# A change to a kernel

A Trainium2 kernel in Tile. Each change is traced through the code before it is run; then its result is given, and at the end why.

## The inputs

From the reference program:

~~~python
D_MODEL = 1024
BATCH = 1
SEQ = 2048
DEPTH = 1
HEAD_DIM = 64
N_ATTN_HEADS = 12
ATTN_WIDTH = N_ATTN_HEADS * HEAD_DIM
N_FOURIER_GROUPS = 4
FOURIER_GROUP_DIM = 64
FOURIER_WIDTH = N_FOURIER_GROUPS * FOURIER_GROUP_DIM
MIX_WIDTH = ATTN_WIDTH + FOURIER_WIDTH
IN_PROJ_WIDTH = 3 * ATTN_WIDTH + FOURIER_WIDTH
DILATED_PATTERNS = ((128, 1), (512, 4), (2048, 16))
N_REL_BUCKETS = 32
REL_MAX_DISTANCE = 1024
D_FF = 2816
CONV_WIDTH = 3
EPS = 1e-6
NEG_INF = -1e30
kernel_name = "hymba_dilated_fnet_convglu_block"
_first_inputs = setup_inputs
_narrow_inputs = setup_inputs
~~~

The reference program's inputs, by name, type and shape:

~~~text
x: float32 [1, 2048, 1024]
norm_mix_gain: float32 [1, 1024]
w_in: float32 [1, 1024, 2560]
attn_out_gain: float32 [1, 768]
rel_bias_table: float32 [32, 12]
fourier_w: float32 [1, 4, 64, 64]
fourier_b: float32 [1, 4, 64]
fourier_out_gain: float32 [1, 256]
w_out: float32 [1, 1024, 1024]
norm_ffn_gain: float32 [1, 1024]
w_gate: float32 [1, 1024, 2816]
w_val: float32 [1, 1024, 2816]
conv_w: float32 [1, 3, 2816]
conv_b: float32 [1, 2816]
w_down: float32 [1, 2816, 1024]
final_norm_gain: float32 [1024]
~~~

## The kernel

This version passes the check below. Parts that the changes do not touch are left out, as marked.

~~~python
import math
from contextlib import ExitStack
import numpy as np
import concourse.bass as bass
import concourse.tile as tile
import concourse.bass_isa as bass_isa
from concourse import mybir
F32 = mybir.dt.float32
F16 = mybir.dt.float16
BF16 = mybir.dt.bfloat16
I32 = mybir.dt.int32
AF = mybir.ActivationFunctionType
OP = mybir.AluOpType
# ... lines 14 to 16 left out
S = 2048
D = 1024
NH = 12
HD = 64
NP = NH // 2
KT = D // 128
AW = NH * HD
FW = 256
DFF = 2816
NF = DFF // 128
EPS = 1e-6
NEG = -1e30
IN_W = 3 * AW + FW
VW = 2 * (HD + 1)
RW = HD + 2
# ... lines 32 to 34 left out
def _shape_constants():
    import jax.numpy as jnp
    nb, max_exact, far = 16, 8, 1024
# ... lines 38 to 40 left out
    for b, (_, d) in enumerate(BRANCHES):
# ... lines 42 to 58 left out
    hi = tw.astype(np.float16)
# ... lines 60 to 74 left out
def sub(ap, off, dims):
    return bass.AP(tensor=ap.tensor, offset=ap.offset + off, ap=dims)
class Block:
    def __init__(self, tc, io, dbg=None, pairs=NP, stop=None):
        self.tc, self.nc, self.io = tc, tc.nc, io
        self.dbg = dbg or {}
        self.pairs = pairs
# ... lines 82 to 95 left out
    def split(self, hi, lo, src, scale):
        nc = self.nc
        nc.scalar.activation(hi, src, AF.Copy, scale=scale)
        nc.vector.scalar_tensor_tensor(lo, src, scale, hi, op0=OP.mult, op1=OP.subtract)
    def split_w(self, hi, lo, src, scale):
        nc = self.nc
        nc.vector.tensor_scalar(src, src, scale, None, op0=OP.mult)
        nc.scalar.activation(hi, src, AF.Copy)
        nc.gpsimd.tensor_tensor(lo, src, hi, op=OP.subtract)
    def rstd(self, ss, dim, name, unit2=None):
# ... lines 106 to 108 left out
        if unit2 is None:
# ... lines 110 to 123 left out
    def rsqrt(self, r, v, name):
# ... lines 125 to 130 left out
        for _ in range(3):
            tt(t, r, r, op=OP.mult)
            tt(t, t, v, op=OP.mult)
            nc.vector.scalar_tensor_tensor(r, t, 1.5, r, op0=OP.add, op1=OP.mult)
    def mm3(self, out, lh, ll, rh, rl, first, last):
        t = self.nc.tensor
        t.matmul(out, lh, rh, start=first, stop=False)
# ... lines 138 to 144 stand in the diff
            ec = ctx.enter_context
            self.const = ec(tc.tile_pool(name="const", bufs=1))
            self.dram = ec(tc.tile_pool(name="dram", bufs=1, space=DRAM))
            with self.pool("smK", 1) as self.small:
                self.consts()
            self.attn_d = self.dram.tile([S, AW], F32, name="attn_d")
            self.four_d = self.dram.tile([S, FW], F32, name="four_d")
            self.x2_d = self.dram.tile([S, D], F32, name="x2_d")
            with ExitStack() as mid:
                ec = mid.enter_context
                self.wst = ec(self.pool("wst", 2))
                with self.pool("smA", 3) as self.small:
                    self.mixer()
                if self.stop in ("attn", "mixer"):
                    nc.sync.dma_start(self.out_ap, self.attn_d[:, :self.pairs * 128] if self.stop == "attn" else self.four_d)
                    self.wp.release()
                    return
                self.small = ec(self.pool("smB", 3))
                self.A0 = ec(self.pool("ga", 1)).tile([128, 7, 2, 4, 128], F16, name="A0")
                self.h2T = ec(self.pool("h2", 1)).tile([128, 2, KT, S], F16, name="h2T")
                self.out_proj()
                if self.stop == "x2":
                    nc.sync.dma_start(self.out_ap, self.x2_d)
# ... lines 168 to 171 left out
    def pool(self, name, bufs, space=None, **kw):
        if space is None:
            return self.tc.tile_pool(name=name, bufs=bufs, reuse_waits="tile", **kw)
        return self.tc.tile_pool(name=name, bufs=bufs, space=space, reuse_waits="tile", **kw)
    def consts(self):
        nc, io, c = self.nc, self.io, self.const
        self.eye = c.tile([128, 128], F32, name="eye")
        nc.sync.dma_start(self.eye, io["c_eye"])
        rp = self.tc.alloc_tile_pool(name="rows", bufs=1, side="right", reuse_waits="tile")
        rows = rp.tile([128, 128], F32, name="rows")
        nc.vector.memset(rows, 0.0)
        for r0, n, key, off in ((R_MIX, 8, "norm_mix_gain", 0), (R_ATT, 6, "attn_out_gain", 0),
                                (R_FOU, 2, "fourier_out_gain", 0), (R_FFN, 8, "norm_ffn_gain", 0),
                                (R_CW, 3 * NF, "conv_w", 0), (R_CB, NF, "conv_b", 0)):
            nc.scalar.dma_start(rows[r0:r0 + n], sub(io[key], off, [[128, n], [1, 128]]))
# ... lines 187 to 191 left out
        rp.release()
        vec = self.vec
        gm = c.tile([128, 4], F32, name="gm")
        for j, (a, b) in enumerate(((R_MIX, R_ATT), (R_ATT, R_FOU), (R_FOU, R_FFN), (R_FFN, R_CW))):
# ... lines 196 to 208 left out
    def load_w(self, src, col, width, row_w, kts, tag, up=13, split_pool=None, name=None):
        nc = self.nc
        st = self.wst.tile([128, kts, width], F32, name="wst_" + tag)
        nc.sync.dma_start(st, sub(src, col, [[row_w, 128], [128 * row_w, kts], [1, width]]))
        am = self.small.tile([128, 1], F32, name="am_" + tag)
        nc.vector.tensor_reduce(am, st.rearrange("p k n -> p (k n)"), axis=AX, op=OP.max, apply_absolute_value=True)
        s, inv = self.pow2(am, up, "w" + tag)
        w = split_pool.tile([128, 2, kts, width], F16, name=name or "w_" + tag)
        self.split_w(w[:, 0], w[:, 1], st, s[:, 0:1])
        return w, inv
    def to_T(self, rows_of, dst, kt0, kts, gcol, mk, n_t0, n_t):
        nc = self.nc
        for k in range(kts):
            t = mk()
            for j in range(n_t):
                nc.tensor.transpose(t[:, j * 128:(j + 1) * 128], rows_of[j][:, k * 128:(k + 1) * 128], self.eye)
            sl = slice(n_t0 * 128, (n_t0 + n_t) * 128)
            self.split(dst[:, 0, kt0 + k, sl], dst[:, 1, kt0 + k, sl], t[:, :n_t * 128],
                       self.gs[:, gcol + k:gcol + k + 1])
# ... lines 228 to 233 stand in the diff
            hT = tc.alloc_tile_pool(name="hT", bufs=1, side="right", reuse_waits="tile")
            self.hT = hT.tile([128, 2, KT, S], F16, name="hT")
            self.qkp = ec(self.pool("qkp", 1))
            with self.pool("pv", 1) as pv, self.pool("fu", 1) as fu, self.pool("psS", 1, PSUM) as self.ps:
                self.mm_bufs, self.fu = 8, fu
                wv = self.load_w(io["w_in"], 2 * AW, 256, IN_W, KT, "v", split_pool=pv)
                with self.pool("xr", 1, side="right") as xr:
                    self.x_chunk(xr, 0)
                    wf, finv = self.load_w(io["w_in"], 3 * AW, FW, IN_W, KT, "v", split_pool=xr, name="wf")
                    self.finv = self.const.tile([128, 1], F32, name="finv")
# ... lines 244 to 249 stand in the diff
                            self.x_chunk(xr, c)
                            self.values(pv, wv, 0, range(2 * c, 2 * c + 2))
# ... lines 252 to 258 stand in the diff
                with self.pool("fg", 1, side="right") as fg:
                    v1 = self.v_units(pv, 1)
                    self.fourier(fg, uT, self.finv, v1)
                    for u in v1:
                        u()
# ... lines 264 to 292 stand in the diff
        nc, io, c = self.nc, self.io, self.const
        if True:
            hot = bv.tile([32, 1152], F32, name="hot")
            nc.scalar.dma_start(hot, io["c_hot"])
            tab = bv.tile([32, NH], F32, name="tab")
            nc.scalar.dma_start(tab, io["rel_bias_table"])
            mk = bv.tile([NH, 1152], F32, name="mk")
            nc.scalar.dma_start(mk, sub(io["c_mask"], 0, [[0, NH], [1, 1152]]))
            out = bv.tile([NH, 1152], F32, name="bvo")
            for j in range(3):
                t = self.mmtile()
                sl = slice(j * 384, (j + 1) * 384)
                nc.tensor.matmul(t[:NH, :384], tab, hot[:, sl], start=True, stop=True)
                nc.vector.tensor_tensor(out[:, sl], t[:NH, :384], mk[:, sl], op=OP.add)
# ... lines 307 to 310 left out
            self.spread_bias(0)
    def spread_bias(self, p):
        if p < self.pairs:
            self.dma(self.bias_d[p], sub(self.bias_1, p * 6 * 384, [[0, 128], [1, 6 * 384]]))
    def x_chunk(self, xr, c):
        nc, io = self.nc, self.io
        rows = []
        for j in range(4):
            r0 = (4 * c + j) * 128
            x = xr.tile([128, D], F32, name="x", bufs=5)
            nc.sync.dma_start(x, sub(io["x"], r0 * D, [[D, 128], [1, D]]))
            sq = xr.tile([128, D], BF16, name="sq", bufs=1)
            ss = self.small.tile([128, 1], F32, name="xss")
            nc.scalar.activation(sq, x, AF.Square, accum_out=ss)
            r = self.rstd(ss, D, "xr")
            nc.vector.tensor_scalar(x, x, r, None, op0=OP.mult)
            rows.append(x)
        self.to_T(rows, self.hT, 0, KT, R_MIX, self.mmtile, 4 * c, 4)
    def v_units(self, pv, j):
        wv = self.load_w(self.io["w_in"], 2 * AW + 256 * j, 256, IN_W, KT, "v", split_pool=pv)
        for t2 in range(S // 256):
            yield lambda t2=t2: self.values(pv, wv, j, range(t2, t2 + 1))
    def values(self, pv, wv, j, t2s):
        nc, io, hT = self.nc, self.io, self.hT
# ... lines 335 to 339 left out
        for t2 in t2s:
            o = self.mmtile()
            for a in range(2):
                tok = slice((2 * t2 + a) * 128, (2 * t2 + a + 1) * 128)
                for k in range(KT):
                    self.mm3(o[:, a * 256:(a + 1) * 256], hT[:, 0, k, tok], hT[:, 1, k, tok],
                             w[:, 0, k], w[:, 1, k], k == 0, k == KT - 1)
            v = pv.tile([128, 2, 4, VW], F16, name="vrow", bufs=2)
            nc.gpsimd.memset(v[:, :, :, HD:HD + 1], 1.0)
            nc.gpsimd.memset(v[:, :, :, VW - 1:VW], 0.0)
            for a in range(2):
                oa = o[:, a * 256:(a + 1) * 256].rearrange("p (h d) -> p h d", d=HD)
                self.split(v[:, a, :, 0:HD], v[:, a, :, HD + 1:VW - 1], oa, 2.0 ** -19)
# ... lines 353 to 370 stand in the diff
        nc.vector.tensor_scalar(t, t, self.ginv[:, 0:1], 2.0 ** 38 / 8, op0=OP.mult, op1=OP.mult)
# ... lines 372 to 461 stand in the diff
                R = at.tile([128, 4, 2, RW], F32, name="R0", bufs=7)
                groups = []
                for g in range(2):
# ... lines 465 to 475 stand in the diff
                groups = []
                for g in range(2):
                    tiles = [(4, rho, 2 * g), (4, rho, 2 * g + 1 if g == 0 else "edge")]
                    groups += [(tiles, h, 2 * g, g == 1 and h == 1) for h in range(2)]
                yield R, groups, lambda R=R, rho=rho: self.rows_dma(R, self.acc_d[1], p * S * 2 * RW, 2 * RW, 4, rho,
                                                                    0, slice(0, 3), 3, out=True)
        else:
            for g in range(4):
                R = at.tile([128, 4, 2, RW], F32, name="R", bufs=3)
                tiles = [(16, 4 * g + j, None) for j in range(4)]
# ... lines 486 to 501 stand in the diff
            st, fin = self.pipe.pop(0)
            if st:
# ... lines 504 to 530 stand in the diff
        w = w or row
        L = S // d
        parts = [(slice(0, 128), full, [[d * row, 128], [128 * d * row, full.stop - full.start], [1, w]],
                  (64 + 128 * m0) * d + r)]
        if edge is not None:
            e = slice(edge, edge + 1)
            parts += [(slice(0, 64), e, [[d * row, 64], [1, w]], r),
                      (slice(64, 128), e, [[d * row, 64], [1, w]], (L - 64) * d + r)]
        for pp, tt, dims, tok in parts:
            v = R[pp, tt]
            v = v.rearrange("p t h r -> p t (h r)") if len(dims) == 3 else v.rearrange("p t h r -> p (t h r)")
            m = sub(dst, base + tok * row, dims)
            if out:
# ... lines 544 to 550 stand in the diff
        nk = L // 128
        hs = slice(h * 64, h * 64 + 64)
        def seq(r, j0, n):
            return slice(r + j0 * d, r + (j0 + n - 1) * d + 1, d)
        plan, o = [], 0
        for (_, r, m) in tiles:
            if m is None:
                plan.append((o, 128, 0, [(slice(0, 128), seq(r, 0, 128), seq(r, 0, 128), [r])]))
                o += 128
            elif m == "edge":
                plan.append((o, 128, 64,
                             [(slice(0, 64), seq(r, 0, 64), seq(r, 0, 128), [r * nk]),
                              (slice(64, 128), seq(r, L - 64, 64), seq(r, L - 128, 128), [r * nk + nk - 1])]))
                o += 128
            else:
                plan.append((o, 256, 0,
                             [(slice(0, 128), seq(r, 64 + 128 * m, 128), seq(r, 128 * m, 256),
# ... lines 568 to 574 stand in the diff
            for (o, wd, _, pieces) in plan:
                for (pp, qs, ks, _) in pieces:
                    nc.tensor.matmul(s_ps[pp, o:o + wd], Tq[:, h, qs], Kd[:, h, ks], start=True, stop=False)
                    nc.tensor.matmul(s_ps[pp, o:o + wd], Tq[hs, h, qs], Kl[hs, ks], start=False, stop=True)
            s_sb = at.tile([128, 512], F32, name="s_sb", bufs=4)
            for j, (o, wd, bc, _) in enumerate(plan):
                nm = R[:, t0 + j, h, RW - 1:RW]
                nc.vector.tensor_tensor_reduce(s_sb[:, o:o + wd], s_ps[:, o:o + wd], bias[:, h, bc:bc + wd],
                                               alpha[:, 1:2], 3.0e38, OP.add, OP.min, nm)
            keep["p"] = s_sb
        def expo():
            s_sb = keep["p"]
            for j, (o, wd, _, _) in enumerate(plan):
                nm = R[:, t0 + j, h, RW - 1:RW]
                nc.scalar.activation(s_sb[:, o:o + wd], s_sb[:, o:o + wd], AF.Exp, scale=-1.0, bias=nm)
        def turn():
            pt = ps.tile([128, 512], F32, name="pt", bufs=2)
            for o in range(0, tot, 128):
                nc.tensor.transpose(pt[:, o:o + 128], keep["p"][:, o:o + 128], self.eye)
            pT = at.tile([128, 2, 512], F16, name="pT", bufs=2)
            nc.scalar.activation(pT[:, 0, :tot], pt[:, :tot], AF.Copy, scale=2.0 ** 14)
            keep["pt"], keep["pT"] = pt, pT
        def rest():
            pt, pT = keep["pt"], keep["pT"]
            nc.vector.scalar_tensor_tensor(pT[:, 1, :tot], pt[:, :tot], 2.0 ** 14, pT[:, 0, :tot],
                                           op0=OP.mult, op1=OP.subtract)
        def sums():
            pT = keep["pT"]
            for j0 in range(0, len(plan), 2):
                av = ps.tile([128, 512], F32, name="av", bufs=2)
                for j in range(2):
                    o, wd, _, pieces = plan[j0 + j]
                    a = j * (HD + 1)
                    for (pp, _, _, blocks) in pieces:
                        for i, n in enumerate(blocks):
                            c = slice(o + i * 128 + pp.start, o + i * 128 + pp.stop)
                            d = av[pp, a:a + HD + 1]
                            self.mm3(d, pT[:, 0, c], pT[:, 1, c], vb[:, n, h, :HD + 1], vb[:, n, h, HD + 1:],
                                     i == 0, i == len(blocks) - 1)
                nc.scalar.activation(R[:, t0 + j0:t0 + j0 + 2, h, :HD + 1],
                                     av[:, :2 * (HD + 1)].rearrange("p (j v) -> p j v", j=2), AF.Copy)
        return scores, expo, turn, rest, sums
    def merge(self, p, q4, Rs, eng):
        nc, at, sm = self.nc, self.at, self.small
        V = [R.rearrange("p t h r -> p (t h) r") for R in Rs]
        nm = [v[:, :, RW - 1] for v in V]
        mn = sm.tile([128, 8], F32, name="mn")
        nc.vector.tensor_tensor(mn, nm[0], nm[1], op=OP.min)
        nc.vector.tensor_tensor(mn, mn, nm[2], op=OP.min)
        e = sm.tile([128, 3, 8], F32, name="mg_e")
        for i in range(3):
            nc.vector.tensor_tensor(e[:, i], mn, nm[i], op=OP.subtract)
        nc.scalar.activation(e, e, AF.Exp)
        el = sm.tile([128, 3, 8], F32, name="mg_l")
        for i in range(3):
            nc.vector.tensor_tensor(el[:, i], e[:, i], V[i][:, :, HD], op=OP.mult)
        nc.vector.tensor_tensor(el[:, 0], el[:, 0], el[:, 1], op=OP.add)
        nc.vector.tensor_tensor(el[:, 0], el[:, 0], el[:, 2], op=OP.add)
        rc = sm.tile([128, 8], F32, name="mg_r")
        nc.vector.reciprocal(rc, el[:, 0])
        nc.vector.tensor_scalar(rc, rc, self.v_inv[p // 2], None, op0=OP.mult)
        nc.vector.tensor_tensor(e, e, rc[:, None, :].to_broadcast([128, 3, 8]), op=OP.mult)
        m = at.tile([128, 8, HD], F32, name="mo", bufs=2)
        for i in range(3):
            dst = m if i == 0 else V[i][:, :, :HD]
# ... lines 640 to 647 stand in the diff
            o = self.mmtile()
            for k in range(KT):
                js = slice(j * 128, (j + 1) * 128)
                self.mm3(o, wf[:, 0, k, js], wf[:, 1, k, js], self.hT[:, 0, k, sl], self.hT[:, 1, k, sl],
                         k == 0, k == KT - 1)
            self.split(uT[j][:, 0, sl], uT[j][:, 1, sl], o, 2.0 ** -19)
    def channel_map(self, xr):
        nc, io, sm = self.nc, self.io, self.small
# ... lines 656 to 659 left out
        for g in range(4):
            q = slice((g % 2) * 64, (g % 2) * 64 + 64)
            nc.sync.dma_start(wb[q, g // 2, q], sub(io["fourier_w"], g * 4096, [[64, 64], [1, 64]]))
        cwf = xr.tile([128, 2, 2, 128], F32, name="cwf")
        for j in range(2):
            o = self.mmtile()
# ... lines 666 to 671 left out
        cw = self.fu.tile([128, 2, 2, 2, 128], F16, name="cw")
# ... lines 673 to 675 left out
    def fourier(self, fp, uT, inv, fill):
        nc, io, sm = self.nc, self.io, self.small
# ... lines 678 to 683 left out
        nc.vector.tensor_scalar(self.kap[:, 1:2], self.kap[:, 1:2], math.sqrt(S * 64.0), None, op0=OP.mult)
        nc.vector.tensor_scalar(kp, kp, 1.0 / math.sqrt(S * 64.0), None, op0=OP.mult)
        nc.vector.tensor_tensor(self.kap[:, 2:3], kp, kp, op=OP.mult)
        G = fp.tile([128, 16, 256], F32, name="G")
        X = [G[:, r] for r in range(9)]
        Y = [None] + [G[:, 8 + r] for r in range(1, 8)]
        def residue(r, n):
            tw = fp.tile([128, 2, 2, 128], F16, name="tw", bufs=2)
            nc.scalar.dma_start(tw, io["c_dft"][:, r])
            o = self.mmtile()
            ov = o.rearrange("p (k j n) -> p k j n", k=2, j=2)
            tok = slice(r, S - 15 + r, 16)
            for j in range(2):
                self.mm3(ov[:, :, j], uT[j][:, 0, tok], uT[j][:, 1, tok], cw[:, 0, j], cw[:, 1, j], True, True)
            z = fp.tile([128, 2, 768], F16, name="z", bufs=2)
            self.split(z[:, 0, 256:], z[:, 1, 256:], o, 2.0 ** -20)
            nc.vector.tensor_scalar(z[:, :, :256], z[:, :, 512:], -1.0, None, op0=OP.mult)
            g = self.mmtile()
            self.mm3(g[:, :n], tw[:, 0, 0], tw[:, 0, 1], z[:, 0, 256:256 + n], z[:, 1, 256:256 + n], True, False)
            self.mm3(g[:, :n], tw[:, 1, 0], tw[:, 1, 1], z[:, 0, :n], z[:, 1, :n], False, True)
            return g
        A, B = OP.add, OP.subtract
        tt = nc.vector.tensor_tensor
        for r in range(8):
            u = next(fill, None)
# ... lines 709 to 721 left out
    def dft16(self, fp, X, Y):
        nc, io = self.nc, self.io
# ... lines 724 to 744 left out
        def put(s1, u, v, op):
            o = fp.tile([128, 256], F32, name="fo", bufs=2)
            tt(o, u, v, op=op)
            nc.sync.dma_start(sub(self.four_d, s1 * 128 * FW, [[FW, 128], [1, FW]]), o)
# ... lines 749 to 756 left out
        put(0, E[0], e, A)
        put(8, E[0], e, B)
# ... lines 759 to 795 left out
    def out_weights(self, fp):
        nc, io, sm = self.nc, self.io, self.small
        self.wo_d = self.dram.tile([128, 2, KT, D], F16, name="wo_d")
        self.wo_c = self.const.tile([128, 2], F32, name="wo_c")
        for n in range(2):
            st, am = [], sm.tile([128, 2], F32, name="am_o")
            for i in range(2):
                t = self.wst.tile([128, KT, 256], F32, name="wst_v")
                nc.sync.dma_start(t, sub(io["w_out"], n * 512 + i * 256, [[D, 128], [128 * D, KT], [1, 256]]))
                nc.vector.tensor_reduce(am[:, i:i + 1], t.rearrange("p k n -> p (k n)"), axis=AX, op=OP.max,
                                        apply_absolute_value=True)
                st.append(t)
# ... lines 808 to 810 left out
            for i in range(2):
                w = fp.tile([128, 2, KT, 256], F16, name="wo_s")
                self.split_w(w[:, 0], w[:, 1], st[i], s[:, 0:1])
                for x in range(2):
                    nc.sync.dma_start(self.wo_d[:, x, :, n * 512 + i * 256:n * 512 + (i + 1) * 256], w[:, x])
    def fourier_out(self):
# ... lines 817 to 823 stand in the diff
            if i == 0:
                stat[g] = sm.tile([128, 8], F32, name="fss")
            t = self.wp.tile([128, AW], F32, name="mrow", bufs=4)[:, :512].rearrange("p (j n) -> p j n", j=2)
            self.dma(t, sub(self.four_d, (8 * g + 2 * i) * 128 * FW, [[FW, 128], [128 * FW, 2], [1, FW]]))
            for j in range(2):
                sq = self.wp.tile([128, AW], F32, name="fo", bufs=2)
                nc.scalar.activation(sq[:, :FW], t[:, j], AF.Square, accum_out=stat[g][:, 2 * i + j:2 * i + j + 1])
                rows[8 * g + 2 * i + j] = t[:, j]
        def norm(g):
# ... lines 833 to 835 left out
            r = sm.tile([128, 8], F32, name="frs")
            self.rsqrt(r, ss, "frs")
            nc.vector.tensor_scalar(r, r, self.kap[:, 0:1], None, op0=OP.mult)
            for i in range(8):
# ... lines 840 to 859 stand in the diff
                nc.gpsimd.tensor_tensor(x, x, e, op=OP.add)
# ... lines 861 to 867 stand in the diff
        for c in range(4):
            if c == 2:
                yield lambda: norm(1)
                self.wo = self.wp.tile([128, 2, 6, D], F16, name="wo")
                self.dma(self.wo, self.wo_d[:, :, :6])
            for k in range(2):
                yield lambda c=c, k=k: turn(c, k)
            for t in range(4 * c, 4 * c + 4):
                for n in range(2):
                    yield lambda t=t, n=n: part(t, n)
            if c == 1:
                for i in range(4):
                    load(1, i)
    def tok_dma(self, t, i, dst, w, out=False):
        parts = [(slice(0, 128), 128 * i - 64)] if i else [(slice(0, 64), 0), (slice(64, 128), S - 64)]
        for pp, r0 in parts:
            d = sub(dst, r0 * w, [[w, pp.stop - pp.start], [1, w]])
            a, b = (d, t[pp]) if out else (t[pp], d)
            self.dma(a, b)
    def load_rows(self, c):
        self.rows[c] = [self.wp.tile([128, AW], F32, name="mrow", bufs=4) for _ in range(4)]
        for j in range(4):
            self.tok_dma(self.rows[c][j], 4 * c + j, self.attn_d, AW)
    def turn_rows(self, c, mk):
        nc, sm, rows = self.nc, self.small, self.rows[c]
        ss = sm.tile([128, 4], F32, name="mss")
        for j in range(4):
            sq = self.wp.tile([128, AW], F32, name="fo", bufs=2)
            nc.scalar.activation(sq, rows[j], AF.Square, accum_out=ss[:, j:j + 1])
        nc.vector.tensor_scalar(ss, ss, 1.0 / AW, EPS, op0=OP.mult, op1=OP.add)
        r = sm.tile([128, 4], F32, name="mrs")
        self.rsqrt(r, ss, "mrs")
        for j in range(4):
            nc.vector.tensor_scalar(rows[j], rows[j], r[:, j:j + 1], None, op0=OP.mult)
        self.mTs[c] = self.wp.tile([128, 2, 6, 512], F16, name="mT", bufs=2)
        self.to_T(rows, self.mTs[c], 0, 6, R_ATT, mk, 0, 4)
    def out_proj(self):
        tc, nc, io, sm = self.tc, self.nc, self.io, self.small
        with ExitStack() as ctx:
# ... lines 907 to 911 left out
            def project(c, j):
                mT = mTs[c]
                x = op.tile([128, D], F32, name="x2", bufs=2)
                self.tok_dma(x, 4 * c + j, self.x2_d, D)
                js = slice(j * 128, (j + 1) * 128)
                for n in range(2):
                    ns = slice(n * 512, (n + 1) * 512)
                    o = ps.tile([128, 512], F32, name="o", bufs=4)
                    for k in range(6):
                        self.mm3(o, mT[:, 0, k, js], mT[:, 1, k, js], w[:, 0, k, ns], w[:, 1, k, ns], k == 0, k == 5)
                    nc.vector.scalar_tensor_tensor(x[:, ns], o, self.wo_c[:, n:n + 1], x[:, ns], op0=OP.mult, op1=OP.add)
                self.tok_dma(x, 4 * c + j, self.x2_d, D, out=True)
                sq = op.tile([128, D], BF16, name="sq", bufs=1)
                ss = sm.tile([128, 1], F32, name="xss")
                nc.scalar.activation(sq, x, AF.Square, accum_out=ss)
                r = self.rstd(ss, D, "xr")
                h = op.tile([128, D], F32, name="h2", bufs=6)
# ... lines 929 to 957 left out
    def glu(self):
        tc, nc, io = self.tc, self.nc, self.io
# ... lines 960 to 965 left out
        with ExitStack() as ctx:
# ... lines 967 to 974 left out
            def prod(n, a, b, first=True, last=True, again=False):
                for k in range(4):
                    for (x, y) in ((0, 0), (0, 1), (1, 0)):
                        for c in range(2):
                            sl = slice(c * 512, (c + 1) * 512)
# ... lines 980 to 1055 left out
        nc, io, sm = self.nc, self.io, self.small
        f = self.wst.tile([128, KT, 256], F32, name="wst_v").rearrange("p (s k) n -> p s (k n)", s=4)
# ... lines 1058 to 1072 left out
            g = self.wst.tile([128, KT, 256], F32, name="wst_v").rearrange("p (s k) n -> p s (k n)", s=4)
# ... lines 1074 to 1081 left out
    def parts(self, dst, src):
        hi, lo = [dst[:, :, x].rearrange("p s k n -> p s (k n)") for x in range(2)]
        self.nc.scalar.activation(hi, src, AF.Copy)
        self.nc.gpsimd.tensor_tensor(lo, src, hi, op=OP.subtract)
# ... lines 1086 to 1090 left out
        nc.scalar.activation(t, gt, AF.Identity, scale=cw[:, 1:2], bias=self.vec[:, R_CB + j:R_CB + j + 1])
# ... lines 1092 to 1100 left out
    def down_scale(self, gp, j):
        nc = self.nc
        st = gp.tile([128, D], F32, name="dws")
        nc.sync.dma_start(st, sub(self.io["w_down"], j * 128 * D, [[D, 128], [1, D]]))
        am = self.small.tile([128, 1], F32, name="am_d")
        nc.vector.tensor_reduce(am, st, axis=AX, op=OP.max, apply_absolute_value=True)
# ... lines 1107 to 1109 left out
    def down(self):
        tc, nc, io, sm = self.tc, self.nc, self.io, self.small
        with ExitStack() as ctx:
# ... lines 1113 to 1120 left out
            _, ap = self.pow2(am, 0, "amx", NF)
# ... lines 1122 to 1129 left out
            for c in range(S // 512):
                sl = slice(c * 512, (c + 1) * 512)
                o = [ps.tile([128, 512], F32, name=f"d{i}") for i in range(8)]
                for k in range(NF):
                    at = dp.tile([128, 512], F32, name="at", bufs=6)
                    nc.sync.dma_start(at, self.a_d[k][:, sl])
                    if c == 0:
                        st = dp.tile([128, D], F32, name="dst", bufs=3)
# ... lines 1138 to 1142 left out
                    for i in range(8):
                        js = slice((i // 2) * 128, (i // 2 + 1) * 128)
                        ns = slice((i % 2) * 512, (i % 2 + 1) * 512)
                        self.mm3(o[i], aT[:, 0, js], aT[:, 1, js], w[k][:, 0, ns], w[k][:, 1, ns], k == 0, k == NF - 1)
                for j in range(4):
# ... lines 1148 to 1150 left out
                    for n in range(2):
                        ns = slice(n * 512, (n + 1) * 512)
# ... lines 1153 to 1161 left out
def kernel(**inputs):
# ... lines 1163 to 1165 left out
    arrays, io = {}, {}
    named = {n: np.ascontiguousarray(inputs[n]) for n in _INS}
    named.update(_shape_constants())
    for n, a in named.items():
        arrays[n] = a
        io[n] = nc.dram_tensor(n, a.shape, mybir.dt.from_np(a.dtype), kind="ExternalInput").ap()
    io["out"] = nc.dram_tensor("out", (1, S, D), F32, kind="ExternalOutput").ap()
# ... lines 1173 to 1175 left out
~~~

## The check

Each version is built for the chip and then run in the instruction-level simulator with its race detector on. The run must end, and the outputs must be finite and agree with the reference within bounds. A version can fail by a data race, a semaphore race, a deadlock, NaN or inf, wrong values, a read of memory that it has not written, or a refusal by the build. The simulator fills memory that was never written with NaN and refuses most reads of bytes that still belong to an earlier tile. Tile gives a tile its slot at its first write; tiles of one tag take their slots in the order in which the code first writes them, while other ready work may be reordered; a deadlock over slots is found when the kernel is built.

## Change 1, to the kernel above

~~~diff
--- before.py
+++ after.py
@@ -138,7 +138,14 @@
         t.matmul(out, lh, rl, start=False, stop=False)
         t.matmul(out, ll, rh, start=False, stop=last)
     def dma(self, dst, src):
-        return self.tc.keep_in_program_order(self.nc.sync.dma_start(dst, src))
+        return self.nc.sync.dma_start(dst, src)
+    def in_order(self, i0):
+        last = {}
+        for i in self.nc.cur_bb.bb.instructions[i0:]:
+            if i.engine in last:
+                self.tc.add_manual_dep(i, last[i.engine].name, mybir.DependencyInfo(
+                    mybir.DependencyClass.NoSync, mybir.DependencyReason.DATA), reason="order")
+            last[i.engine] = i
     def run(self):
         tc, nc, io = self.tc, self.nc, self.io
         with ExitStack() as ctx:
@@ -228,6 +235,7 @@
     def mixer(self):
         tc, nc, io = self.tc, self.nc, self.io
         self.v_d = self.dram.tile([S, NP, 2 * VW], F16, name="v_d")
+        self.qk, self.al, self.G = {}, {}, None
         self.acc_d = [None] + [self.dram.tile([NP, S, 2 * RW], F32, name=f"acc_d{b}") for b in (1, 2)]
         with ExitStack() as ctx:
             ec = ctx.enter_context
@@ -244,6 +252,9 @@
                     nc.vector.tensor_copy(self.finv, finv)
                     uT = [fu.tile([128, 2, S], F16, name=f"uT{j}") for j in range(2)]
                     self.values(pv, wv, 0, range(0, 2))
+                    self.qk_load(0)
+                    self.qk_scale(0)
+                    self.qk_split(0)
                     qk = self.qk_units(0)
                     for c in range(4):
                         if c:
@@ -252,7 +263,7 @@
                         self.fourier_in(wf, uT, c)
                         if c == 2:
                             self.channel_map(xr)
-                        for _ in range(10):
+                        for _ in range(16):
                             next(qk)()
                 with self.pool("bv", 1, side="right") as bv:
                     self.bias_vectors(bv)
@@ -264,29 +275,17 @@
                     self.out_weights(fg)
                     for u in self.v_units(pv, 2):
                         u()
+                    if self.pairs > 1:
+                        self.qk_load(1)
+                        self.qk_scale(1)
+                        self.qk_split(1)
             if self.stop == "mixer":
                 self.wp = hT
                 return
             self.at = ec(self.pool("at", 1))
             self.ps = ec(self.pool("psA", 1, PSUM))
             self.mm_bufs = 2
-            self.todo, self.later, self.ahead = [], [], []
-            self.pipe, self.put = [], None
-            self.vb_next = self.v_blocks(0, 2 if self.pairs == 1 else 0)
-            self.bias = {}
-            for b in range(3):
-                self.load_bias(0, b, self.nxt[3])
-            for p in range(self.pairs):
-                self.cur = self.nxt
-                if p + 1 < self.pairs:
-                    fill = self.qk_units(p + 1)
-                else:
-                    hT.release()
-                    self.wp = tc.alloc_tile_pool(name="wp", bufs=1, side="right", reuse_waits="tile")
-                    fill = self.fourier_out()
-                self.attend(p, fill, p + 1 == self.pairs)
-            for _ in range(3):
-                self.step(None, None)
+            self.attention(hT)
     def mmtile(self):
         return self.ps.tile([128, 512], F32, name="mm", bufs=self.mm_bufs)
     def bias_vectors(self, bv):
@@ -353,18 +352,18 @@
             nc.sync.dma_start(sub(self.v_d, t2 * 256 * NP * 2 * VW + j * 4 * VW,
                                   [[NP * 2 * VW, 128], [128 * NP * 2 * VW, 2], [1, 4 * VW]]),
                               v.rearrange("p a h d -> p a (h d)"))
-    def qk_units(self, p):
-        nc, io, qp, hT = self.nc, self.io, self.qkp, self.hT
+    def qk_load(self, p):
         st = self.wst.tile([128, 2, KT, 128], F32, name="wst_v")
         for i in range(2):
-            self.dma(st[:, i], sub(io["w_in"], i * AW + p * 128,
-                                            [[IN_W, 128], [128 * IN_W, KT], [1, 128]]))
+            self.dma(st[:, i], sub(self.io["w_in"], i * AW + p * 128, [[IN_W, 128], [128 * IN_W, KT], [1, 128]]))
+        self.qk_w = st
+    def qk_scale(self, p):
+        nc, st = self.nc, self.qk_w
         am = self.small.tile([128, 2], F32, name="am_qk")
         nc.vector.tensor_reduce(am, st.rearrange("p i k n -> p i (k n)"), axis=AX, op=OP.max, apply_absolute_value=True)
         s, inv = self.pow2(am, 13, "wqk", 2)
-        w = qp.tile([128, 2, 2, KT, 128], F16, name="wqk")
         for i in range(2):
-            self.split_w(w[:, i, 0], w[:, i, 1], st[:, i], s[:, i:i + 1])
+            nc.vector.tensor_scalar(st[:, i], st[:, i], s[:, i:i + 1], None, op0=OP.mult)
         al = self.small.tile([128, 4], F32, name="alpha")
         t = al[:, 0:1]
         nc.vector.tensor_tensor(t, inv[:, 0:1], inv[:, 1:2], op=OP.mult)
@@ -372,90 +371,139 @@
         nc.vector.tensor_scalar(t, t, self.ginv[:, 0:1], None, op0=OP.mult)
         nc.vector.tensor_scalar(al[:, 1:2], t, -1.0, None, op0=OP.mult)
         nc.vector.tensor_scalar(al[:, 2:3].bitcast(I32), t.bitcast(I32), -1, 254 << 23, op0=OP.mult, op1=OP.add)
+        self.al[p] = al
+    def qk_split(self, p):
+        w = self.qkp.tile([128, 2, 2, KT, 128], F16, name="wqk")
+        for i in range(2):
+            self.nc.scalar.activation(w[:, i, 0], self.qk_w[:, i], AF.Copy)
+            self.nc.gpsimd.tensor_tensor(w[:, i, 1], self.qk_w[:, i], w[:, i, 0], op=OP.subtract)
+        self.wqk = w
+    def qk_units(self, p):
+        nc, qp, hT, w = self.nc, self.qkp, self.hT, self.wqk
         Tq = qp.tile([128, 2, S], F16, name="Tq", bufs=2)
         Kd = qp.tile([128, 2, S], F16, name="Kd", bufs=2)
         Kl = qp.tile([128, S], F16, name="Kl", bufs=2)
-        self.nxt = (Tq, Kd, Kl, al)
-        def part(c, i, q):
+        self.qk[p] = (Tq, Kd, Kl)
+        keep = {}
+        def part(c, i, k):
             sl = slice(c * 512, (c + 1) * 512)
-            if q == 0:
-                self.qk_out = self.mmtile()
-            o = self.qk_out
-            ks = ((0, 1), (2, 3), (4, 5), (6,), (7,))[q]
-            for k in ks:
-                self.mm3(o, w[:, i, 0, k], w[:, i, 1, k], hT[:, 0, k, sl], hT[:, 1, k, sl], k == 0, k == KT - 1)
-            if q < 4:
+            if k == 0:
+                keep["o"] = self.mmtile()
+            o = keep["o"]
+            self.mm3(o, w[:, i, 0, k], w[:, i, 1, k], hT[:, 0, k, sl], hT[:, 1, k, sl], k == 0, k == KT - 1)
+            if k < KT - 1:
                 return
             hi = qp.tile([128, 512], F16, name="qkh", bufs=2)
             lo = qp.tile([128, 512], F16, name="qkl", bufs=2) if i == 0 else Kl[:, sl]
             self.split(hi, lo, o, 2.0 ** -19)
             a, b = slice(0, 64), slice(64, 128)
             dst = Tq if i == 0 else Kd
-            self.dma(dst[a, 0, sl], hi[a])
-            self.dma(dst[b, 1, sl], hi[b])
             src = lo if i == 0 else hi
-            self.dma(dst[b, 0, sl], src[a])
-            self.dma(dst[a, 1, sl], src[b])
+            def put():
+                self.dma(dst[a, 0, sl], hi[a])
+                self.dma(dst[b, 1, sl], hi[b])
+                self.dma(dst[b, 0, sl], src[a])
+                self.dma(dst[a, 1, sl], src[b])
+            self.after(1, put)
         for c in range(S // 512):
             for i in range(2):
-                for q in range(5):
-                    yield lambda c=c, i=i, q=q: part(c, i, q)
-    def load_bias(self, p, b, al):
-        nc = self.nc
+                for k in range(KT):
+                    yield lambda c=c, i=i, k=k: part(c, i, k)
+    def after(self, n, fn):
+        if self.G is None:
+            fn()
+        else:
+            self.timers.setdefault(self.G + n, []).append(fn)
+    def load_bias(self, p, b):
         w, off = (256, 0) if b < 2 else (128, 64)
         t = self.at.tile([128, 2, w], F32, name=f"bias{b}", bufs=1 + b // 2)
         for h in range(2):
             base, pitch = p * 128 * 6 * 384 + (3 * h + b) * 384 + 127 + off, 6 * 384 - 1
             self.dma(t[:, h], sub(self.bias_d, base, [[pitch, 128], [1, w]]))
-        nc.vector.tensor_scalar(t, t, al[:, 2:3], None, op0=OP.mult)
         self.bias[p, b] = t
+    def scale_bias(self, p, b):
+        self.nc.vector.tensor_scalar(self.bias[p, b], self.bias[p, b], self.al[p][:, 2:3], None, op0=OP.mult)
     def v_blocks(self, p, b):
         d = BRANCHES[b][1]
-        v = self.at.tile([128, 16, 2, VW], F16, name="vb", bufs=2)
+        v = self.vb[p, b] = self.at.tile([128, 16, 2, VW], F16, name="vb", bufs=2)
         n = S // d // 128
         row = NP * 2 * VW
         for r in range(d) if n > 1 else [0]:
             dims = [[d * row, 128], [128 * d * row, n] if n > 1 else [row, 16], [1, 2 * VW]]
             cnt = n if n > 1 else 16
             self.dma(v[:, r * n:r * n + cnt].rearrange("p n h d -> p n (h d)"),
-                                   sub(self.v_d, p * 2 * VW + r * row, dims))
-        return v
-    def attend(self, p, fill, last):
-        nc, at = self.nc, self.at
-        self.Tq, self.Kd, self.Kl, self.alpha = self.cur
-        self.spread_bias(p + 1)
-        order = (2, 1, 0) if last else (0, 1, 2)
-        count, self.p = 0, p
-        more = p + 1 < self.pairs
-        for b in order:
-            vb, self.vb_next = self.vb_next, None
-            for R, groups, after in self.batches(p, b, last):
-                for tiles, h, t0, done in groups:
-                    if count in (8, 13, 18, 23) and self.todo:
-                        self.todo.pop(0)()
-                    if count in (12, 17, 22, 27) and self.put:
-                        self.put()
-                        self.put = None
-                    self.step(self.group(h, b, vb, tiles, R, t0), after if done else None)
-                    for _ in range(2 if p + 2 == self.pairs and count % 6 == 5 else 1):
-                        u = next(fill, None)
-                        if u:
-                            u()
-                    count += 1
-                    if (count == 3 and self.todo) or (count == 27 and last):
-                        self.ahead.append(self.others(p if count == 27 else p - 1, 0))
-                    if more and count in (26, 30, 38):
-                        self.load_bias(p + 1, {26: 0, 30: 2, 38: 1}[count], self.nxt[3])
-                    if self.vb_next is None and count % 8 == 5:
-                        nb = order.index(b) + 1
-                        if nb < 3:
-                            self.vb_next = self.v_blocks(p, order[nb])
-                        elif more:
-                            self.vb_next = self.v_blocks(p + 1, 2 if p + 2 == self.pairs else 0)
-        for u in fill:
-            u()
-        self.todo, self.later = self.later, []
-    def batches(self, p, b, last):
+                     sub(self.v_d, p * 2 * VW + r * row, dims))
+    def order(self, p):
+        return (2, 1, 0) if p + 1 == self.pairs else (0, 1, 2)
+    def plan(self, p):
+        at = lambda n, fn: self.timers.setdefault(40 * p + n, []).append(fn)
+        n = p + 1
+        last = n == self.pairs
+        if not last:
+            at(0, lambda: self.spread_bias(n))
+            for b, load, scale in ((0, 18, 32), (2, 22, 33), (1, 34, 46)):
+                at(load, lambda b=b: self.load_bias(n, b))
+                at(scale, lambda b=b: self.scale_bias(n, b))
+        if n + 1 < self.pairs:
+            at(4, lambda: self.qk_load(n + 1))
+            at(14, lambda: self.qk_scale(n + 1))
+            at(35, lambda: self.qk_split(n + 1))
+        g = 0
+        for i, b in enumerate(self.order(p)):
+            nxt = (p, self.order(p)[i + 1]) if i < 2 else (n, self.order(n)[0])
+            if nxt[0] < self.pairs:
+                at(g + 4, lambda nxt=nxt: self.v_blocks(*nxt))
+            g += 8 if b == 2 else 16
+        if p:
+            for q4, load, mix in ((0, 3, 8), (1, 4, 13), (2, 14, 18), (3, 19, 23)):
+                at(load, lambda q4=q4: self.others(p - 1, q4))
+                at(mix, lambda q4=q4: self.mix(p - 1, q4, self.nc.gpsimd, 4))
+        if last:
+            for q4, load, mix, put in ((0, 27, 31, 3), (1, 28, 35, 3), (2, 32, 39, 3), (3, 36, 43, 0)):
+                at(load, lambda q4=q4: self.others(p, q4))
+                at(mix, lambda q4=q4, put=put: self.mix(p, q4, self.nc.gpsimd if put else self.nc.vector, put))
+            at(35, lambda: self.load_rows(0))
+            at(39, lambda: self.turn_rows(0, self.mmtile))
+            at(42, lambda: self.load_rows(1))
+    def attention(self, hT):
+        nc, tc = self.nc, self.tc
+        i0 = len(nc.cur_bb.bb.instructions)
+        self.timers, self.pipe, self.R0, self.Ro, self.bias, self.vb = {}, [], {}, {}, {}, {}
+        self.v_blocks(0, self.order(0)[0])
+        for b in range(3):
+            self.load_bias(0, b)
+            self.scale_bias(0, b)
+        self.G = 0
+        for p in range(self.pairs):
+            self.plan(p)
+            fill = self.qk_units(p + 1) if p + 1 < self.pairs else self.fourier
+            count = 0
+            for b in self.order(p):
+                for R, groups, fin in self.batches(p, b):
+                    for tiles, h, t0, done in groups:
+                        for fn in self.timers.pop(self.G, []):
+                            fn()
+                        n = 2 if p + 1 < self.pairs or count % 8 == 7 else 1
+                        us = [u for u in (next(fill, None) for _ in range(n)) if u] if count else []
+                        self.step(self.group(p, h, b, tiles, R, t0), fin if done else None, us)
+                        self.G += 1
+                        count += 1
+                        if p + 2 == self.pairs and count == 36:
+                            assert next(fill, None) is None
+                            hT.release()
+                            self.wp = tc.alloc_tile_pool(name="wp", bufs=1, side="right", reuse_waits="tile")
+                            self.fourier = self.fourier_out()
+        us = list(self.fourier)
+        for _ in range(4):
+            for fn in self.timers.pop(self.G, []):
+                fn()
+            self.step(None, None, us)
+            us = []
+            self.G += 1
+        assert not self.timers
+        self.G = None
+        self.in_order(i0)
+    def batches(self, p, b):
         at = self.at
         if b == 0:
             for q4 in range(4):
@@ -465,11 +513,8 @@
                     m = 4 * q4 + 2 * g - 1
                     tiles = [(1, 0, m if m >= 0 else "edge"), (1, 0, m + 1)]
                     groups += [(tiles, h, 2 * g, g == 1 and h == 1) for h in range(2)]
-                if last:
-                    after = lambda p=p, q4=q4, R=R: self.mix_last(p, q4, R)
-                else:
-                    after = lambda p=p, q4=q4, R=R: self.later.append(lambda: self.mix(p, q4, R, nc_eng=self.nc.gpsimd))
-                yield R, groups, after
+                self.R0[p, q4] = R
+                yield R, groups, None
         elif b == 1:
             for rho in range(4):
                 R = at.tile([128, 4, 2, RW], F32, name="R", bufs=3)
@@ -486,16 +531,17 @@
                 yield R, [(tiles, h, 0, h == 1) for h in range(2)], lambda R=R, g=g: self.dma(
                     sub(self.acc_d[2], p * S * 2 * RW + 4 * g * 2 * RW, [[16 * 2 * RW, 128], [1, 4 * 2 * RW]]),
                     R.rearrange("p t h r -> p (t h r)"))
-    def step(self, stages, after):
-        self.pipe.append((stages, after))
-        due = lambda back: self.pipe[-1 - back][0] if len(self.pipe) > back else None
-        old = due(2)
+    def step(self, stages, fin, units):
+        self.pipe.append((stages, fin))
+        old = self.pipe[-3][0] if len(self.pipe) > 2 else None
         if old:
             old[2]()
         if stages:
             stages[0]()
         if old:
             old[3]()
+        for u in units[:1]:
+            u()
         if stages:
             stages[1]()
         if len(self.pipe) > 3:
@@ -504,27 +550,22 @@
                 st[4]()
             if fin:
                 fin()
+        for u in units[1:]:
+            u()
     def others(self, p, q4):
-        out = []
+        out = self.Ro[p, q4] = []
         for b in (1, 2):
             o = self.at.tile([128, 4, 2, RW], F32, name=f"Ro{b}", bufs=2)
             self.rows_dma(o, self.acc_d[b], p * S * 2 * RW, 2 * RW, 1, 0, *self.rows0(q4))
             out.append(o)
-        return out
-    def mix_last(self, p, q4, R):
-        self.mix(p, q4, R, nc_eng=self.nc.vector if q4 == 3 else self.nc.gpsimd)
-        self.put()
-        if q4 == 1:
-            self.load_rows(0)
-        elif q4 == 2:
-            self.turn_rows(0, self.mmtile)
-        elif q4 == 3:
-            self.load_rows(1)
-    def mix(self, p, q4, R, nc_eng):
-        Ro = self.ahead.pop(0)
-        if q4 + 1 < 4:
-            self.ahead.append(self.others(p, q4 + 1))
-        self.put = self.merge(p, q4, [R] + Ro, nc_eng)
+    def mix(self, p, q4, eng, put):
+        m = self.merge(p, q4, [self.R0.pop((p, q4))] + self.Ro.pop((p, q4)), eng)
+        store = lambda: self.rows_dma(m.rearrange("p (t h) r -> p t h r", h=2), self.attn_d, p * 128, AW, 1, 0,
+                                      *self.rows0(q4), out=True, w=128)
+        if put:
+            self.after(put, store)
+        else:
+            store()
     def rows0(self, q4):
         return (0, slice(1, 4), 0) if q4 == 0 else (4 * q4 - 1, slice(0, 4), None)
     def rows_dma(self, R, dst, base, row, d, r, m0, full, edge, out=False, w=None):
@@ -544,7 +585,7 @@
                 self.dma(m, v)
             else:
                 self.dma(v, m)
-    def group(self, h, b, vb, tiles, R, t0):
+    def group(self, p, h, b, tiles, R, t0):
         nc, at, ps = self.nc, self.at, self.ps
         d = BRANCHES[b][1]
         L = S // d
@@ -568,7 +609,7 @@
                                [r * nk + m, r * nk + m + 1])]))
                 o += 256
         tot = plan[-1][0] + plan[-1][1]
-        Tq, Kd, Kl, alpha, bias = self.Tq, self.Kd, self.Kl, self.alpha, self.bias[self.p, b]
+        (Tq, Kd, Kl), alpha, bias, vb = self.qk[p], self.al[p], self.bias[p, b], self.vb[p, b]
         keep = {}
         def scores():
             s_ps = ps.tile([128, 512], F32, name="s", bufs=2)
@@ -640,8 +681,7 @@
             eng.tensor_tensor(dst, V[i][:, :, :HD], e[:, i, :, None].to_broadcast([128, 8, HD]), op=OP.mult)
             if i:
                 eng.tensor_tensor(m, m, dst, op=OP.add)
-        return lambda: self.rows_dma(m.rearrange("p (t h) r -> p t h r", h=2), self.attn_d, p * 128, AW, 1, 0,
-                                     *self.rows0(q4), out=True, w=128)
+        return m
     def fourier_in(self, wf, uT, c):
         sl = slice(c * 512, (c + 1) * 512)
         for j in range(2):
@@ -817,7 +857,7 @@
         nc, io, sm = self.nc, self.io, self.small
         w = self.qkp.tile([128, 2, 2, KT, 128], F16, name="wqk").rearrange("p x i k n -> p x i (k n)")
         self.dma(w, self.wo_d[:, :, 6:])
-        mT = [self.qkp.tile([128, 2, S], F16, name=n, bufs=2) for n in ("Tq", "Kd")]
+        mT = []
         self.mTs, self.rows = {}, {}
         rows, stat = {}, {}
         def load(g, i):
@@ -840,20 +880,27 @@
                 t = rows[8 * g + i]
                 nc.vector.tensor_scalar(t, t, r[:, i:i + 1], None, op0=OP.mult)
         def turn(c, k):
+            if not mT:
+                mT.extend(self.qkp.tile([128, 2, S], F16, name=n, bufs=2) for n in ("Tq", "Kd"))
             t = self.mmtile()
             for j in range(4):
                 nc.tensor.transpose(t[:, j * 128:(j + 1) * 128], rows[4 * c + j][:, k * 128:(k + 1) * 128], self.eye)
             sl = slice(c * 512, (c + 1) * 512)
             self.split(mT[k][:, 0, sl], mT[k][:, 1, sl], t, self.gs[:, R_FOU + k:R_FOU + k + 1])
+        xs = {}
+        def x_load(i):
+            xs[i] = self.wst.tile([128, KT, 256], F32, name="wst_v").rearrange("p (j k) n -> p j (k n)", j=2)
+            self.dma(xs[i], sub(io["x"], 2 * i * 128 * D, [[D, 128], [128 * D, 2], [1, D]]))
         def part(t, n):
-            if n == 0 and t % 2 == 0:
-                self.xp = self.wst.tile([128, KT, 256], F32, name="wst_v").rearrange("p (j k) n -> p j (k n)", j=2)
-                self.dma(self.xp, sub(io["x"], t * 128 * D, [[D, 128], [128 * D, 2], [1, D]]))
+            if n == 0 and t == 0:
+                x_load(0)
+            if n == 0 and t % 2 and t < 15:
+                x_load(t // 2 + 1)
             o = self.mmtile()
             ts_, ns = slice(t * 128, (t + 1) * 128), slice(n * 512, (n + 1) * 512)
             for k in range(2):
                 self.mm3(o, mT[k][:, 0, ts_], mT[k][:, 1, ts_], w[:, 0, k, ns], w[:, 1, k, ns], k == 0, k == 1)
-            x = self.xp[:, t % 2, ns]
+            x = xs[t // 2][:, t % 2, ns]
             if n:
                 e = self.wp.tile([128, AW], F32, name="fo", bufs=2)[:, :512]
                 nc.scalar.activation(e, o, AF.Copy, scale=self.wo_c[:, n:n + 1])
@@ -861,7 +908,8 @@
             else:
                 nc.vector.scalar_tensor_tensor(x, o, self.wo_c[:, n:n + 1], x, op0=OP.mult, op1=OP.add)
             if n == 1 and t % 2 == 1:
-                self.dma(sub(self.x2_d, (t - 1) * 128 * D, [[D, 128], [128 * D, 2], [1, D]]), self.xp)
+                self.after(1, lambda: self.dma(sub(self.x2_d, (t - 1) * 128 * D, [[D, 128], [128 * D, 2], [1, D]]),
+                                               xs[t // 2]))
         for i in range(4):
             load(0, i)
         yield lambda: norm(0)
~~~

### Trace

1. Hunks, in order.
   - `dma` drops `keep_in_program_order`. `in_order` adds NoSync edges along each engine.
   - `mixer`: new `qk`, `al`, `G`. Load, scale and split of pair 0 move ahead of `qk_units(0)`. 10 units per chunk become 16. Pair 1's weights are prepared before attention, and `attention(hT)` replaces the loop.
   - `qk_units` is cut into load, scale, split and 64 units (tags wst_v, alpha, wqk, Tq, Kd, Kl, qkh, qkl, mm). `after` defers the copies.
   - `load_bias`/`scale_bias`, `v_blocks` into `self.vb`, `plan` with timers, `batches`, `step`, `others`, `mix`, `group`, and `merge` returning `m`.
   - `fourier_out`: lazy `mT`, `x_load` one pair of rows ahead, deferred store.

2. Edges. `add_manual_dep(i, last[i.engine].name, ...)` ties each instruction to its predecessor on the same engine. The form is from the dependent to the one it follows, so each edge points back in program order. Could this make a deadlock? Only if a tile's first write precedes, in program order, the last access of the tile whose slot it needs. The main rotations are therefore counted below. Data waits come from the accesses traced earlier. The added edges are extra, and no printed line removes a data wait. How the builder merges a NoSync edge with an existing data edge is not printed.

3. Clock. Per pair: b=0 has 4 × 4 groups, b=1 has 16, b=2 has 8, so 40. Group G runs `scores` and `expo` at step G, `turn` and `rest` at G+2 (`self.pipe[-3]`), and `sums` and `fin` at G+3. Timers fire before the step.

4. Units. 4 chunks × 2 × 8 = 64. The mixer takes 4 × 16 = 64, which agrees. In attention, count 0 takes none, then 2 per step, so units end at count 32. The first `split` is at count 4 with `put` at 5; the last `put` is at 33. Pair p+1 scores at 40. Tq/Kd/Kl have two slots: the slot overwritten belongs to p-1, last read at its step 39. qkh is written at 4 and 8, its `put` at 5. The assert at count 36 finds an exhausted generator, and `hT.release()` follows the last hT read at 32.

5. Weights. wqk has one slot. `qk_split(p+2)` at 35 follows the last reading unit at 32. The generator reads `self.wqk` at count 1, when it is still pair p+1's. `qk_w` is loaded at 4, scaled at 14, split at 35, in one of two wst_v slots. alpha has 3 slots: `al[p+2]` at 14 coexists with p and p+1, and `al[p-1]` was last read at the previous step 39. `scale_bias(n, b)` at 32 finds `al[n]` made a pair earlier, or in the mixer for n=1.

6. Bias. bias0 (one slot) reloads at 18, last scored at 15. bias1 (one slot) reloads at 34, last scored at 31, and is scaled at 46, step 6 of the next pair. Does the last pair, with order (2, 1, 0), need it sooner? Its b=1 begins at 8, so 6 suffices. bias2 has two slots. `spread_bias(n)` at 0 precedes the load at 18.

7. vb, two slots. Pair p: b=1 loads at 4; b=2 at 20 over b=0, last summed at 18; the next pair at 36 over b=1, last summed at 34. Last pair: b=1 at 4 over the previous b=2, summed at 42, i.e. 2. b=0 loads at 12 over b=2, summed at 10. All releases lie earlier.

8. Result tiles. R has 3 slots; first writes at 32, 34, 36, 38 meet releases at 26, 30, 34, 36. In the last pair, writes at 0, 2, 4, 6 (40, 42, 44, 46) meet 38, 40, 42, 44. R0 has 7 slots: the eighth live request is (p+1, 3) at 12, and (p, 0) was mixed at 8. The next pair's first write finds (p, 1) mixed.

9. `others` reads what `fin` stores. Ordinary pair: acc_d[2] is finished at 42, so `others(p-1, 0)` at 3 (43) reads written rows. Last pair: b=1 ends at group 23, `fin` at 26, load at 27. Ro slots: loads 3, 4, 14, 19 against mixes 8, 13, 18, 23; last pair loads 27, 28, 32, 36 against mixes 31, 35, 39, 43. Each third load follows the first mix. Last mixes against sums: q4=0 sums at 30, mix 31; q4=1 at 34, mix 35; q4=2 at 38, mix 39; q4=3 at 42, mix 43. mo never has two stores outstanding.

10. Reads of attn_d. `load_rows(0)` at 35 needs q4=0 of pair 5, stored at 31+3=34, and q4=0 of pair 4, stored at 8+4=12. `load_rows(1)` at 42 needs q4=1, stored at 35+3=38. Both reads follow their writes in program order, and the DRAM tile dependence supplies the wait.

11. Fourier units: 2 norms + 4 × (2 + 8) = 42. Pair 5 offers 39, plus doubles at 7, 15, 23, 31, 39. Cumulative at 38 is 38+4=42, so `list(self.fourier)` is empty. That matters: draining several parts in one step would put an `x_load` ahead of a deferred store. Is mrow free at 35? `turn(3, 1)` is unit 34, taken at count 31, so it is. `load_rows(1)` at 42 follows `turn_rows(0)` at 39.

12. wst_v in `part`. x pair i+1 loads three units or more after pair i-1's final part. One double per eight steps leaves at least two steps between, and `after(1, ...)` stores in the first. Example: pair 0's last part is unit 7 at count 7, stored at 8; `x_load(2)` is unit 10 at count 9. `part(15, n)` reads xs[7], loaded at t=13.
    - Two `next` calls precede execution, so generator-body DMAs may come early. The mrow loads for g=1 need only `turn(1, k)`, units 12 and 13, long done by unit 22. The wo load shares no slot.
    - Lazy `mT` first writes at count 2 over pair 4's Tq/Kd, whose scores ended at the previous 39. wqk is free for w.

13. Tail: steps 240 to 243. Group 239 turns at 241 and sums at 242; the mix at 243 uses put=0 and stores directly. The q4=2 store is due at 242, so no timer remains for the assert. PSUM: s, pt, av and mm with two banks each make 8, unchanged. `keep["o"]` holds one mm slot while no other mm user runs during qk units.

14. Names. `self.fourier` hides the method only after the mixer has called it. `batches` no longer reads `last`. Closures take arguments or defaults. New operands repeat old forms: gpsimd subtract touches SBUF only, which satisfies the Trainium skill's PSUM page. `split` reads PSUM on ScalarE and VectorE.

15. Weighing. No slot request precedes its release, and no read precedes its write. The riskiest new access is `x_load` over a slot awaiting a deferred store, closed by the three-unit distance and by the generator ending at count 38. What remains is the unprinted handling of the added edges. The forecast is a pass.

Verdict before the run: it passes the check (chance of passing: 85 in 100).

### Result

The version passed the check.

## Why change 1 passed

A near version deadlocked:

~~~text
DeadlockException: Deadlock detected!
Tile wst_v_12642 (needed by I-12643, InstDMACopy from kernel.py::141) is waiting for a slot of tag 'wst_v' (without tag= or offset=, a tile's tag is its name) of pool 'wst' (bufs=2); all of that tag's slots are held by wst_v_12452, wst_v_12454.
Tile R_12854 (needed by I-12872, InstCustomDveAnt from kernel.py::623) is waiting for a slot of tag 'R' (without tag= or offset=, a tile's tag is its name) of pool 'at' (bufs=3); all of that tag's slots are held by R_12420, R_12537, R_12652.
If the tiles on a line above must be live at the same time, raise bufs= for their tag or give some of them another tag.
[cut]
~~~

From that version to this one:

~~~diff
--- before.py
+++ after.py
@@ -460,5 +460,5 @@
                 at(mix, lambda q4=q4: self.mix(p - 1, q4, self.nc.gpsimd, 4))
         if last:
-            for q4, load, mix, put in ((0, 27, 30, 3), (1, 28, 34, 3), (2, 31, 38, 3), (3, 35, 42, 0)):
+            for q4, load, mix, put in ((0, 27, 31, 3), (1, 28, 35, 3), (2, 32, 39, 3), (3, 36, 43, 0)):
                 at(load, lambda q4=q4: self.others(p, q4))
                 at(mix, lambda q4=q4, put=put: self.mix(p, q4, self.nc.gpsimd if put else self.nc.vector, put))
@@ -893,9 +893,8 @@
             self.dma(xs[i], sub(io["x"], 2 * i * 128 * D, [[D, 128], [128 * D, 2], [1, D]]))
         def part(t, n):
-            if n == 0 and t % 2 == 0:
-                if t == 0:
-                    x_load(0)
-                if t < 14:
-                    x_load(t // 2 + 1)
+            if n == 0 and t == 0:
+                x_load(0)
+            if n == 0 and t % 2 and t < 15:
+                x_load(t // 2 + 1)
             o = self.mmtile()
             ts_, ns = slice(t * 128, (t + 1) * 128), slice(n * 512, (n + 1) * 512)
~~~

The easiest place to break is the third `x_load`. Tag `wst_v` of pool `wst` has two slots, and the store that ends a tile's life is deferred by `self.after(1, ...)`.

In the last pair, `part(1, 1)` is unit 7 and `part(2, 0)` is unit 8. Count 7 doubles the units, so both run in one step, while the store of `xs[0]` fires only at count 8.

The near version called `x_load(2)` in `part(2, 0)`. With `in_order` fixing the DMA order, that load waited for a slot freed only by a store behind it. The message fits: `wst_v_12642` waits, held by `wst_v_12452` and `wst_v_12454`, likely `xs[0]` and `xs[1]`, which the near version loaded together at `t == 0`. The waiting `R_12854` is likely a knock-on: the stores that release R tiles queue behind the stuck load.

Here `if n == 0 and t % 2 and t < 15:` puts `x_load(2)` in `part(3, 0)`, unit 10 at count 9, after the store at 8. The distance is three units or more for every later load. The other hunk mends a separate fault that the message does not report: the near version's mixes at 30, 34, 38 and 42 fire before the step that runs the last sums of the same q4, and the new times are one step later.

The rule comes from code and message: under a fixed order, a slot's last access must precede its next tile's first write where both are on the same engine. The build found the near version's deadlock, so no program reached a chip.

The trace in hindsight. The forecast was right. Step 12 decided it, with units 7 and 10 and counts 7, 8 and 9; step 11 supports it, since 38 + 4 = 42 units leave `list(self.fourier)` empty.

One statement is false. Step 14: "Closures take arguments or defaults"; `lambda: self.qk_load(n + 1)` and the `x2_d` store take neither. They capture locals that are not rebound within their call, so they are still sound.

The recounts of R, R0, Ro, vb, bias and alpha slots hold. Step 2 left open how the builder treats the added edges; the pass settles that they build here without deadlock. No step rested on a guess about left-out lines.

To carry over. When a change fixes instruction order and defers a store that frees a slot, check every step that runs two units at once: where both are on the same engine, the tile that needs that slot must not be loaded before the deferred store is issued.
